# A change to a kernel

A Trainium2 kernel in Tile. Each change is traced through the code before it is run; then its result is given, and at the end why.

## The inputs

From the reference program:

~~~python
D_MODEL = 1024
BATCH = 1
SEQ = 512
DEPTH = 2
CTX_LEN = 256
GRID_W = 64
HG_WIDTH = D_MODEL // 2
HG_DIM = 128
HG_HEADS = HG_WIDTH // HG_DIM
CHUNK = 64
DA_WIDTH = D_MODEL // 4
DA_HEADS = 4
DA_V = DA_WIDTH // DA_HEADS
DA_QK = DA_V // 2
DA_QK_WIDTH = DA_HEADS * 2 * DA_QK
Q_BLOCK = 128
ROPE_THETA = 10000.0
ROPE_AXIS_DIM = DA_QK // 2
FT_WIDTH = D_MODEL // 4
FT_GROUPS = 4
MIX_WIDTH = HG_WIDTH + DA_WIDTH + FT_WIDTH
IN_SPLITS = (HG_WIDTH, HG_WIDTH, HG_WIDTH, HG_WIDTH, HG_WIDTH, DA_QK_WIDTH, DA_QK_WIDTH, DA_WIDTH, FT_WIDTH)
IN_WIDTH = sum(IN_SPLITS)
FF_HIDDEN = ((8 * D_MODEL // 3 + 255) // 256) * 256
N_MOD = 6
EPS = 1e-6
kernel_name = "hymba_style_hgrn2_diffattn_fnet_dit"
_drawn_inputs = setup_inputs
def setup_inputs(seed: int = 0) -> dict:
    key = jax.random.key(seed)
    ks = jax.random.split(key, 15)
    f32 = jnp.float32
    nrm = lambda k, s: jax.random.normal(k, s, f32)
    return {
        "x": nrm(ks[0], (BATCH, SEQ, D_MODEL)),
        "c": nrm(ks[1], (BATCH, D_MODEL)),
        "ctx": nrm(ks[2], (BATCH, CTX_LEN, D_MODEL)),
        "c_ctx": nrm(ks[3], (D_MODEL,)),
        "w_mod": nrm(ks[4], (DEPTH, D_MODEL, N_MOD * D_MODEL)) * (0.5 * D_MODEL ** -0.5),
        "b_mod": nrm(ks[5], (DEPTH, N_MOD * D_MODEL)) * 0.01,
        "norm_g": 1.0 + 0.02 * nrm(ks[6], (DEPTH, 4, D_MODEL)),
        "w_in": nrm(ks[7], (DEPTH, D_MODEL, IN_WIDTH)) * D_MODEL ** -0.5,
        "w_out": nrm(ks[8], (DEPTH, MIX_WIDTH, D_MODEL)) * MIX_WIDTH ** -0.5,
        "hg_lb_logits": 0.1 * nrm(ks[9], (2, DEPTH, HG_WIDTH)),
        "hg_onorm": 1.0 + 0.02 * nrm(ks[10], (DEPTH, HG_DIM)),
        "da_lambda": 0.1 * nrm(ks[11], (DEPTH, 4, DA_QK)),
        "da_subln": 1.0 + 0.02 * nrm(ks[12], (DEPTH, DA_V)),
        "w_ffn_in": nrm(ks[13], (DEPTH, D_MODEL, 2 * FF_HIDDEN)) * D_MODEL ** -0.5,
        "w_ffn_out": nrm(ks[14], (DEPTH, FF_HIDDEN, D_MODEL)) * FF_HIDDEN ** -0.5,
    }
def setup_inputs(seed=0):
    import zlib
    import numpy as np
    out = dict(_drawn_inputs(seed))
    spreads = {}
    factors = {'norm_g': 3.05, 'hg_lb_logits': 8.0, 'hg_onorm': 8.0, 'da_subln': 8.0}
    for name, (base, spread) in spreads.items():
        noise = np.random.default_rng([zlib.crc32(name.encode()), seed]).standard_normal(out[name].shape)
        drawn = base * np.exp(spread * noise) if base else spread * noise
        out[name] = __import__('jax').numpy.asarray(drawn.astype(out[name].dtype))
    for name, factor in factors.items():
        out[name] = (out[name] * factor).astype(out[name].dtype)
    return out
~~~

## The kernel

This version passes the check below. Parts that the changes do not touch are left out, as marked.

~~~python
import math
from contextlib import ExitStack
import numpy as np
import concourse.bass as bass
import concourse.tile as tile
from concourse import mybir
F32 = mybir.dt.float32
F32R = mybir.dt.float32r
U8 = mybir.dt.uint8
AF = mybir.ActivationFunctionType
ALU = mybir.AluOpType
AX = mybir.AxisListType
D = 1024
SEQ = 512
CTX = 256
T = SEQ + CTX
NT = T // 128
NTC = CTX // 128
DEPTH = 2
FF = 2816
NFF = FF // 128
EPS = 1e-6
QSCALE = 32 ** -0.5
GRID_W = 64
NW, NR = 5, 3
# ... lines 26 to 32 left out
def lam_init(l):
    return 0.8 - 0.6 * math.exp(-0.3 * l)
# ... lines 35 to 50 left out
        self.st2 = self.take(12)
        self.sto = self.take(24)
        self.sta = self.take(24)
        self.mh = self.take(24)
        self.sm = self.take(32)
        self.u = self.take(576)
        self.km = self.take(512)
        self.end = self.o
    def take(self, n):
        r = self.o
        self.o += n
        return r
class Clock:
    LAT = {'pe': 250, 'ac': 200, 'dv': 150, 'po': 100, 'dma': 1150}
    def __init__(self):
        self.t = dict.fromkeys(('pe', 'ac', 'dv', 'po', 'dma'), 0.0)
        self.w, self.rd, self.bank, self.known = {}, {}, {}, {}
        self.last = 0.0
    def cells(self, ap):
        dims = [(d[0], d[1]) for d in ap.ap]
        key = (ap.tensor.name, ap.offset, tuple(dims))
        if key not in self.known:
            ps = dims[0][0]
            starts, width = [ap.offset % ps if ps else ap.offset], 1
            for st, n in dims[1:]:
                if st >= 64 and n <= 16:
                    starts = [o + st * i for o in starts for i in range(n)]
                else:
                    width += st * (n - 1)
            idx = np.unique(np.concatenate([np.arange(o, o + width) for o in starts]))
            self.known[key] = (ap.tensor.name, idx)
        return self.known[key]
    def of(self, table, name):
        if name not in table:
            table[name] = np.zeros(1 << 16)
        return table[name]
    def op(self, eng, cost, outs, ins, extra=0.0, waw=True):
        start, lat = self.t[eng], self.LAT[eng]
        banks = set()
        for aps, out in ((ins, False), (outs, True)):
            for ap in aps:
                name, idx = self.cells(ap)
                if name.startswith('P_') or name == 'P':
                    banks |= {int(i) for i in set(idx // 512)}
                    continue
                if waw or not out:
                    start = max(start, self.of(self.w, name)[idx].max() + lat)
                if out:
                    start = max(start, self.of(self.rd, name)[idx].max() + lat)
        for b in banks:
            for e, v in self.bank.get(b, {}).items():
                if e != eng:
                    start = max(start, v + lat)
        self.t[eng] = start + cost
        done = start + cost + extra
        for ap in ins:
            name, idx = self.cells(ap)
            r = self.of(self.rd, name)
            r[idx] = np.maximum(r[idx], done)
        for ap in outs:
            name, idx = self.cells(ap)
            self.of(self.w, name)[idx] = done
        for b in banks:
            self.bank.setdefault(b, {})[eng] = done
        if eng != 'pe':
            self.last = max(self.last, done + self.LAT['pe'])
    def free(self, b):
        return max([v for e, v in self.bank.get(b, {}).items() if e != 'pe'], default=0.0) + self.LAT['pe']
    def written(self, ap):
        name, idx = self.cells(ap)
        return float(self.of(self.w, name)[idx].max()) + self.LAT['pe']
class Builder:
    def __init__(self, tc, ctx, ins, out):
        self.tc, self.nc, self.ins, self.out = tc, tc.nc, ins, out
        nc = self.nc
        gp = ctx.enter_context(tc.tile_pool(name="arena", bufs=1))
        pp = ctx.enter_context(tc.tile_pool(name="psum", bufs=1, space=bass.MemoryType.PSUM))
        self.L = Layout()
        self.gp = gp
        cuts = [A0, A0 + 6144, B0, B0 + 6144, C0, VB, X0, W0, RAW0, self.L.end]
        self.reg = [[a, b, None, None] for a, b in zip(cuts, cuts[1:])]
        for i, k in enumerate('rrfffffrf'):
            self.mode(i, k)
        self.M = gp.tile([128, 7, 128], U8, name="M")
        self.P = pp.tile([128, 4096], F32, name="P")
        p0 = self.P[:, 0:1]
        self.pt, self.poff, self.pps = p0.tensor, p0.offset, p0.ap[0][0]
        self.sides = []
        self.ck = Clock()
        self.ready = {}
        self.have, self.gated = set(), set()
    def mode(self, i, k):
        a, b, _, old = self.reg[i]
        if old != k:
            t = self.gp.tile([128, b - a], F32, tag=f"reg{i}", name=f"reg{i}{k}")
            self.reg[i] = [a, b, t, k]
    def find(self, off):
        for a, b, t, _ in self.reg:
            if a <= off < b:
                return a, b, t
    def S(self, off, n):
        a, b, t = self.find(off)
        assert off + n <= b
        return t[:, off - a:off - a + n]
    def V(self, off, *dims, p0=0, np_=128):
        a, b, t = self.find(off)
        t0 = t[:, off - a:off - a + 1]
        ps = t0.ap[0][0]
        return bass.AP(t0.tensor, t0.offset + p0 * ps, [[ps, np_]] + [list(d) for d in dims])
    def B(self, b, n=512, o=0):
        return self.P[:, b * 512 + o:b * 512 + o + n]
    def W(self, o, n):
        return self.P[:, o:o + n]
    def PV(self, b, o, *dims):
        return bass.AP(self.pt, self.poff + b * 512 + o, [[self.pps, 128]] + [list(d) for d in dims])
    @staticmethod
    def r(ap):
        return ap.bitcast(F32R)
    @staticmethod
    def cols(ap):
        n = 1
        for d in ap.shape[1:]:
            n *= d
        return n
    @property
    def now(self):
        return self.ck.t['pe']
    def mm(self, out, lhsT, rhs, start=True, stop=True):
        n, m = self.cols(rhs), self.cols(lhsT)
        if rhs.dtype == F32R:
            t = max(0.417 * n, 105)
        elif m == 32:
            t = 0.5 * n
        elif m == 64 and n == 64:
            t = 112
        else:
            t = 425 if n < 96 else max(215, 1.69 * n)
        self.ck.op('pe', t, [out], [lhsT, rhs])
        self.nc.tensor.matmul(out, lhsT, rhs, start=start, stop=stop)
    def mm3(self, out, lh, ll, rh, rl, start, stop):
        r = self.r
        self.mm(out, r(lh), r(rh), start, False)
        self.mm(out, r(lh), r(rl), False, False)
        self.mm(out, r(ll), r(rh), False, stop)
    def tr(self, out, in_):
        self.ck.op('pe', 107, [out], [in_])
        self.nc.tensor.transpose(out, in_, self.S(self.L.ident, 128))
    @staticmethod
    def aps(*xs):
        return [x for x in xs if x is not None and not isinstance(x, (int, float))]
    def act(self, out, in_, func=AF.Copy, **kw):
        acc = kw.get('accum_out')
        ps, sc = in_.tensor.name.startswith('P'), self.aps(kw.get('scale'), kw.get('bias'))
        self.ck.op('ac', (51 if ps else 93) + 0.833 * self.cols(in_) + 93 * (len(sc) + (acc is not None)),
                   self.aps(out, acc), [in_] + sc)
        self.nc.scalar.activation(out=out, in_=in_, func=func, **kw)
    def dve(self, n, outs, ins):
        self.ck.op('dv', 68 + 1.042 * n, outs, ins)
    def tt(self, out, a, b, op):
        self.dve(self.cols(out), [out], [a, b])
        self.nc.vector.tensor_tensor(out=out, in0=a, in1=b, op=op)
    def ts(self, out, a, s1, s2=None, op0=ALU.mult, op1=None):
        k, sc = 1.0 if a.tensor.name.startswith('P') else 0.5, self.aps(s1, s2)
        self.dve(self.cols(out) * k + 58 * len(sc), [out], [a] + sc)
        if op1 is None:
            self.nc.vector.tensor_scalar(out=out, in0=a, scalar1=s1, scalar2=None, op0=op0)
        else:
            self.nc.vector.tensor_scalar(out=out, in0=a, scalar1=s1, scalar2=s2, op0=op0, op1=op1)
    def stt(self, out, a, s, b, op0, op1):
        self.dve(self.cols(out) + 58 * (not isinstance(s, (int, float))), [out], self.aps(a, s, b))
        self.nc.vector.scalar_tensor_tensor(out=out, in0=a, scalar=s, in1=b, op0=op0, op1=op1)
    def copy(self, out, a):
        self.dve(self.cols(out) * (1.0 if a.tensor.name.startswith('P') else 0.5), [out], [a])
        self.nc.vector.tensor_copy(out, a)
    def pool(self, out, a, b, op, t=150):
        self.ck.op('po', t, [out], [a, b])
        self.nc.gpsimd.tensor_tensor(out=out, in0=a, in1=b, op=op)
    def dma(self, out, in_, q=None):
        sb = [x for x in (out, in_) if type(x.tensor).__name__ != 'DRamTensorHandle' and len(x.ap) and x.ap[0][0] >= 512]
        n = 1
        for d in out.shape:
            n *= d
        if q:
            self.ck.op('po', 1040, [], [in_])
            self.ck.t['dma'] = max(self.ck.t['dma'], self.ck.t['po'] + 650)
        dst = out in sb if False else any(x is out for x in sb)
        self.ck.op('dma', n / 90, [out] if dst else [], [x for x in sb if x is not out], 1000, q is None)
        (q or self.nc.sync).dma_start(out=out, in_=in_)
    def rsqrt_mean(self, dst, src, n, w):
        g, mh = self.nc.gpsimd, self.S(self.L.mh, w)
        self.ck.op('po', 160, [dst], [src])
        g.tensor_scalar(out=dst, in0=src, scalar1=1.0 / n, scalar2=EPS, op0=ALU.mult, op1=ALU.add)
        self.pool(dst, dst, mh, ALU.pow, 300 + 165 * w)
    def step(self, lane):
        self.ck.last = 0.0
        try:
            r = next(lane[0])
            self.ready[id(lane)] = r or self.ck.last
        except StopIteration:
            lane.pop(0)
    def due(self, any_=False):
        best = None
        for lane in self.sides:
            if lane:
                t = self.ready.get(id(lane), 0)
                if (any_ or t <= self.now) and (best is None or t < best[0]):
                    best = (t, lane)
        return best
    def step_any(self):
        t, lane = self.due(True)
        self.ck.t['pe'] = max(self.now, t)
        self.step(lane)
    def busy(self):
        return any(self.sides)
    def drive(self, main, drain=True):
        for c in main:
            if isinstance(c, float):
                while c > self.now:
                    b = self.due(True)
                    if b is None or b[0] >= c:
                        break
                    self.step_any()
                continue
            if callable(c):
                while not c():
                    assert self.busy(), "stuck"
                    self.step_any()
                continue
# ... lines 279 to 292 left out
    def build_seq(self):
        I = self.ins
        seq = []
        def w(a):
            seq.append((a, 'w'))
        def raw(a, tag):
            seq.append((a, tag))
        def mod(l, m):
            return [I['wmod'][l, m, p] for p in range(8)]
# ... lines 302 to 345 left out
        self.n_dma = self.n_proc = self.n_w = self.n_freed = 0
        self.extra, self.eager, self.pending, self.half = None, False, None, False
        self.slots = []
        self.n_hi = 0
    def pump(self, upto=-1):
        seq, go = self.seq, True
        while go:
            go = False
            if self.n_dma < len(seq) and self.slots:
                it = seq[self.n_dma]
# ... lines 356 to 375 left out
    def get(self):
        while self.seq[self.n_w][1] != 'w':
            self.n_w += 1
        k = self.n_w
        self.n_w += 1
        while k >= self.n_proc:
            self.pump(k)
            if k >= self.n_proc:
                self.more(force=True)
        assert k < self.n_proc, "stuck"
        return W0 + (self.seq[k][2] % NW) * 2048
    def done(self, n=1):
        self.n_freed += n
        self.pump()
        self.more(n)
    def get_raw(self, tag='g'):
        k = self.rq[tag].pop(0)
        while k >= self.n_dma:
            self.pump()
            if k >= self.n_dma:
                self.more(force=True)
        return self.seq[k][3]
    def done_raw(self, rw):
        self.slots.append((rw - RAW0) // 1024)
        self.pump()
    def extra_time(self):
        if self.pending is not None:
            return max([self.ck.written(self.S(o, 512)) for o in self.pending] + [self.ck.free(self.gb)] * self.half)
        busy = self.ck.t['dv'] - 300 if self.on_v else self.ck.free(self.gb)
        if self.half:
            return busy
        k = self.rq['g'][0]
        return max(self.ck.written(self.S(self.seq[k][3], 1024)), busy) if k < self.n_dma else None
    def extra_due(self):
        t = self.extra_time()
        return t is not None and t <= self.now
    def more(self, n=1, force=False):
        assert self.extra or not force, "stuck"
        while n and self.extra:
# ... lines 415 to 424 left out
    def gemv(self, mods, src, free, b, wr):
        L = self.L
        self.gb, self.on_v = b, False
        for l, m, nh in [(l, m, nh) for l, m in mods for nh in range(2)]:
            for p in range(4):
                rw = src()
                for q in range(2):
                    kc = 2 * p + q
                    j = kc % 4
                    self.mm(self.P[32 * j:32 * j + 32, b * 512:b * 512 + 512], self.S(L.condT + kc * 32, 32),
                            self.S(rw + q * 512, 512), kc < 4, kc >= 4)
                free(rw)
# ... lines 437 to 448 left out
            self.dve(32, [v], [p])
            self.nc.vector.tensor_reduce(out=v, in_=p, axis=AX.X, op=ALU.add)
            self.tt(v, v, self.V(L.bcol + (l * 6 + m) * 8 + 4 * nh, (1, 4), (0, 2)), ALU.add)
            if m % 3:
# ... lines 453 to 457 left out
    def gemv_v(self, mods, src, free, b, acc):
        L = self.L
        self.gb, self.on_v = b, True
        for l, m, nh in [(l, m, nh) for l, m in mods for nh in range(2)]:
            nc_ = 2 if l == 0 or m < 2 else 1
            for p in range(4):
                rw = src()
                for q in range(2):
# ... lines 466 to 472 left out
                    if q == 0:
                        self.half = True
                        yield
                        self.half = False
                free(rw)
                if p < 3:
# ... lines 479 to 482 left out
            for z in range(0, 4, n):
# ... lines 484 to 490 left out
                self.dve(512, [v], [p])
                self.nc.vector.tensor_reduce(out=v, in_=p, axis=AX.X, op=ALU.add)
            self.pending, self.half = None, False
            v = self.V(co + 8 * nh, (2, 4), (1, nc_))
            self.tt(v, v, self.V(L.bcol + (l * 6 + m) * 8 + 4 * nh, (1, 4), (0, nc_)), ALU.add)
# ... lines 496 to 501 left out
    def gate(self, l, m, goff, after=None):
        L = self.L
# ... lines 504 to 517 left out
    def norm(self, t, junk):
        L = self.L
        st, s1 = self.S(L.st + t, 1), self.S(L.st + 6 + t, 1)
        for nh, o in enumerate((st, s1)):
            self.act(self.S(junk, 512), self.S(X0 + t * 1024 + nh * 512, 512), AF.Square, accum_out=o)
        self.pool(st, st, s1, ALU.add)
        self.rsqrt_mean(st, st, D, 1)
    def normed(self, t):
        return self.ck.written(self.S(self.L.st + t, 1)) - 250
    def scaled(self, t, y):
        st, x = self.S(self.L.st + t, 1), X0 + t * 1024
        self.ts(self.S(y[0], 512), self.S(x, 512), st)
        self.act(self.S(y[1], 512), self.S(x + 512, 512), AF.Copy, scale=st)
    def turned(self, y):
        return max(self.ck.written(self.S(o, 512)) for o in y)
    def turn(self, y, b0, b1):
        bb = (b0, b1)
        for kc in range(8):
            self.tr(self.B(bb[kc // 4], 128, (kc % 4) * 128), self.S(y[kc // 4] + kc % 4 * 128, 128))
    def adaln(self, t, l, i, H, fulls, b0, b1, between=None):
        L = self.L
        c = 0 if t >= NTC else 1
        bb = (b0, b1)
        ca, cb = L.mod + (l * 6 + 3 * i + 1) * 16 + c, L.mod + (l * 6 + 3 * i) * 16 + c
        for hf in range(2):
            for q in range(4):
                kc = hf * 4 + q
                A, Bc = self.S(ca + 2 * kc, 1), self.S(cb + 2 * kc, 1)
                o, p = self.S(fulls[hf] + q * 128, 128), self.B(bb[hf], 128, q * 128)
                if hf == 0:
                    self.ts(o, p, A, Bc, ALU.mult, ALU.add)
                else:
                    self.act(o, p, AF.Identity, scale=A, bias=Bc)
        if between:
            between()
        for hf in (1, 0):
            f = self.V(fulls[hf], (128, 4), (1, 128))
            hi = self.V(H + hf * 4 * T + t * 128, (T, 4), (1, 128))
            lo = self.V(H + 8 * T + hf * 4 * T + t * 128, (T, 4), (1, 128))
            self.act(self.r(hi), f)
            self.tt(self.r(lo), f, hi, ALU.subtract)
    def bank(self):
        self.bk = (self.bk + 1) % self.nbk
        self.cur = self.bk0 + self.bk
        return self.cur
    def spare(self):
        return 3 if self.nbk == 2 and self.extra is None and not self.sides[2] else self.aux()
    def aux(self):
        return 13 - self.cur if self.nbk == 2 else 7
    def proj_f(self, H, segs, cb):
        w = self.get()
        for o, n in segs:
            b = self.bank()
            yield self.ck.free(b)
            for kc in range(8):
                self.mm3(self.B(b, n), self.S(w + kc * 128, 128), self.S(w + 1024 + kc * 128, 128),
                         self.S(H + kc * T + o, n), self.S(H + (8 + kc) * T + o, n), kc == 0, kc == 7)
                if kc % 2:
                    yield
            cb(b, o, n)
        self.done()
    def proj_t(self, H, tiles, npc, n, cb, ok=None):
        ws = []
        per = 8 // npc
        for i, t in enumerate(tiles):
            if ok:
                yield lambda: ok(t)
                yield self.ck.written(self.V(H + t * 128, (T, 16), (1, 128)))
            b = self.bank()
            yield self.ck.free(b)
            for kc in range(8):
                if kc // per == len(ws):
                    ws.append(self.get())
                w = ws[kc // per] + (kc % per) * n
                self.mm3(self.B(b, n), self.S(H + kc * T + t * 128, 128), self.S(H + (8 + kc) * T + t * 128, 128),
                         self.S(w, n), self.S(w + 1024, n), kc == 0, kc == 7)
                if i == len(tiles) - 1 and kc % per == per - 1:
                    self.done()
                if kc % 2:
                    yield
            cb(t, b)
    def oF(self, h):
        return self.RB + (h % 2) * 1536
    def oq(self, h):
        return self.RB + 9216 + (h % 2) * 768
    def oQP(self, h):
        return self.RB + 3072 + (h % 2) * 1536
    def oKS(self, h):
        return self.RB + 6144 + (h % 2) * 1536
    def osc(self, h, c):
        o = 128 * (c - self.c0)
        if self.l == 0:
            return X0 + (4608 if h % 2 == 0 else 3072) + o
        return (self.L.u if h % 2 == 0 else X0 + 1536) + o
    def gla_levels(self, h):
        while self.n_post < h - 1:
            yield
        L = self.L
        F, q, QP, KS = self.oF(h), self.oq(h), self.oQP(h), self.oKS(h)
        t0, nl = self.c0 * 128, T - self.c0 * 128
        KM = (X0 + 3840 if self.l == 0 else L.km) - t0
        chunks = list(range(2, NT)) if self.c0 else [0, 1, 2, 3, 4, 5]
        self.ts(self.S(KS, 2 * T), self.S(F, 2 * T), -1.0, 1.0, ALU.mult, ALU.add)
        self.tt(self.S(self.osc(h, self.c0), nl), self.S(KS + t0, nl), self.S(KS + T + t0, nl), ALU.add)
        self.tt(self.S(QP + t0, nl), self.S(q + t0, nl), self.S(F + T + t0, nl), ALU.mult)
        self.tt(self.S(QP + T + t0, nl), self.S(q + t0, nl), self.S(F + t0, nl), ALU.mult)
        def bks(lev):
            return (3 + lev % 2, 5, 256 * (lev % 2))
        def dst(lev, c, o=0, n=128):
            a, b, co = bks(lev)
            return self.B(a, n, (c - 2) * 128 + o) if c >= 2 else self.B(b, n, co + c * 128 + o)
        def groups(lev):
            a, b, co = bks(lev)
            return ([(0, 2, b, co)] if self.c0 == 0 else []) + [(2, 4, a, 0)]
        def mixed(s):
            nb0 = (T - t0) // (2 * s)
            self.act(self.V(KM + t0, (2 * s, nb0), (s, 2), (1, s)), self.V(KS + t0, (2 * s, nb0), (s + T, 2), (1, s)))
        yield
        for c in chunks:
            self.mm(dst(1, c), self.S(self.osc(h, c), 128), self.S(q + c * 128, 128))
        for c, n, b, co in groups(1):
            self.act(self.S(self.osc(h, c), n * 128), self.B(b, n * 128, co))
        mixed(1)
        yield
        tot = F
        for lev in range(7):
            s = 1 << lev
            nb = T // (2 * s)
            dims = ((2 * s, 64 // s), (s + T, 2), (1, s))
            for c in chunks:
                if lev == 6:
                    for hf in range(2):
                        o = dst(lev, c, 64 * (1 - hf), 64)
                        self.mm(o[64 * hf:64 * hf + 64], self.S(KS + T * hf + 128 * c + 64 * hf, 64),
                                self.S(QP + T * (1 - hf) + 128 * c + 64 * (1 - hf), 64))
                else:
                    self.mm(dst(lev, c), self.S(KM + 128 * c, 128), self.V(QP + 128 * c, *dims))
            b0 = t0 // (2 * s)
            bd = ((2 * s, nb), (1, s))
            bl = ((2 * s, nb - b0), (1, s))
            n1 = T // s
            def scores():
                for c, n, b, co in groups(lev):
                    mk = self.M[:, lev, :]
                    mk = bass.AP(mk.tensor, mk.offset, [list(mk.ap[0]), [0, n], [1, 128]])
                    o, i = self.V(self.osc(h, c), (128, n), (1, 128)), self.PV(b, co, (128, n), (1, 128))
                    self.dve(n * 128, [o], [o, i])
                    self.nc.vector.copy_predicated(o, mk, i)
            k0, k1 = self.V(KS, *bd), self.V(KS + T + s, *bd)
            self.tt(k0, k0, self.V(tot + 1, (2, nb), (0, s)), ALU.mult)
            self.tt(k1, k1, self.V(tot + n1, (2, nb), (0, s)), ALU.mult)
            if lev < 5:
                mixed(2 * s)
            q0, q1 = self.V(QP + t0, *bl), self.V(QP + T + s + t0, *bl)
            self.tt(q0, q0, self.V(tot + n1 + 2 * b0 + 1, (2, nb - b0), (0, s)), ALU.mult)
            self.tt(q1, q1, self.V(tot + 2 * b0, (2, nb - b0), (0, s)), ALU.mult)
            due = self.ck.last
            new = L.tot + 12 * (h % 2) if lev == 6 else (q if lev % 2 == 0 else F)
            self.tt(self.V(new, (nb, 2), (1, nb)), self.V(tot, (n1, 2), (2, nb)), self.V(tot + 1, (n1, 2), (2, nb)), ALU.mult)
            scores()
            tot = new
            yield due
        self.n_lev = h + 1
        self.sides[1].append(self.gla_post(h))
    def gla_post(self, h):
        L = self.L
        QP, KS, KT = self.oQP(h), self.oKS(h), self.RB + 10752
        tot = L.tot + 12 * (h % 2)
        fw = [0, 1, 2, 3, 4]
        bw = [1, 0, 5, 4, 3]
        def trs(b, lst, slot):
            for i, (d, c) in enumerate(lst):
                self.tr(self.B(b, 128, i * 128), self.S(KS + d * T + c * 128, 128))
            self.act(self.S(KT + slot * 128, len(lst) * 128), self.B(b, len(lst) * 128))
        trs(6, [(0, c) for c in fw[:4]], 0)
        trs(7, [(1, c) for c in bw[:4]], 5)
        yield
        trs(6, [(0, fw[4])], 4)
        trs(7, [(1, bw[4])], 9)
        yield
        def U(b, i, slot, c):
            self.mm(self.B(b, 128, i * 128), self.S(KT + slot * 128, 128), self.S(VB + c * 512 + h * 128, 128))
        def chain(b, i, n, c, d, idx):
            o = self.S(KS + (d * 5 + idx) * 128, 128)
            if idx == 0:
                self.act(o, self.B(b, 128, i * 128))
            else:
                self.stt(o, self.S(KS + (d * 5 + idx - 1) * 128, 128), self.S(tot + d * 6 + c, 1),
                         self.B(b, 128, i * 128), ALU.mult, ALU.add)
        for i in range(4):
            U(6, i, i, fw[i])
        for i in range(4):
            U(7, i, 5 + i, bw[i])
        for i in range(4):
            chain(6, i, 4, fw[i], 0, i)
            chain(7, i, 4, bw[i], 1, i)
        yield
        U(6, 0, 4, fw[4])
        U(7, 0, 9, bw[4])
        chain(6, 0, 4, fw[4], 0, 4)
        chain(7, 0, 4, bw[4], 1, 4)
        yield
        fs = {1: 0, 2: 1, 3: 2, 4: 3, 5: 4}
        bs = {0: 0, 5: 1, 4: 2, 3: 3, 2: 4}
        for c0, n, b in [(2, 4, 6)] + ([(0, 2, 7)] if self.c0 == 0 else []):
            for c in range(c0, c0 + n):
                o = self.B(b, 128, (c - c0) * 128)
                v = self.S(VB + c * 512 + h * 128, 128)
                ops = [(self.S(self.osc(h, c), 128), v)]
                if c in fs:
                    ops.append((self.S(QP + T + c * 128, 128), self.S(KS + fs[c] * 128, 128)))
                if c in bs:
                    ops.append((self.S(QP + c * 128, 128), self.S(KS + (5 + bs[c]) * 128, 128)))
                for i, (a, bb) in enumerate(ops):
                    self.mm(o, a, bb, i == 0, i == len(ops) - 1)
            self.act(self.V(OB + c0 * 512 + h * 128, (512, n), (1, 128)), self.PV(b, 0, (128, n), (1, 128)))
            for c in range(c0, c0 + n):
                self.act(self.S(KT + (c % 4) * 128, 128), self.B(b, 128, (c - c0) * 128), AF.Square,
                         accum_out=self.S(L.sto + c * 4 + h, 1))
            yield
        self.n_post = h + 1
        z, n = self.c0 * 4 + h, NT - self.c0
        v = self.V(L.sto + z, (4, n))
        self.rsqrt_mean(v, v, 4 * 128, n)
    def hl(self, b):
        return VB + 1536 * (b % 2)
    def prep(self, b):
        L = self.L
# ... lines 746 to 749 left out
        p = self.aux()
        self.mm(self.B(p), self.S(perm, 128), x)
        ro = [self.V(rope, (1, 8), (0, 64)), self.V(rope + 8, (0, 8), (1, 64)),
              self.V(rope + 72, (1, 8), (0, 64)), self.V(rope + 80, (0, 8), (1, 64))]
# ... lines 754 to 766 left out
    def stk(self, isq):
        return self.RB + 3072 * isq
    def stack(self, b):
        isq, hl = b % 2, self.hl(b)
        o0 = CTX if isq and self.l else 0
        n = T - o0
        for blk, part in enumerate((0, 0, 1) if isq else (0, 1, 0)):
            src = self.S(hl + T * part + o0, n)
            dst = self.V(self.stk(isq) + o0, (T, 4), (1, n), p0=32 * blk, np_=32)
            self.dma(self.r(dst), self.r(src), self.nc.gpsimd)
    def attention(self):
        L, RB, l = self.L, self.RB, self.l
        ATO, PR, WT = RB + 10752, RB + 6144, RB + 9216
# ... lines 780 to 783 left out
        def keys(t):
            return (T, 6) if t >= NTC else (CTX, 2)
        def sm(i, k):
            return self.S(L.sm + (i % 2) * 8 + k, 1)
        def rec(i, m):
            return self.S(L.sm + 16 + 2 * (i % 8) + m, 1)
        def pr(i, m):
            return PR + (i % 2) * 1536 + m * 768
        def scores(i):
            j, t, hh = units[i]
            nk, _ = keys(t)
            ks, qs = self.stk(0), self.stk(1)
            base[1] = 1024 if self.extra is None else 768
            for m in range(2):
                hm = 2 * hh + m
                qa = self.r(self.S(qs + hm * T + t * 128, 128)[:96])
                n0 = min(nk, 512 if base[m] % 512 == 0 else 256)
                for o, w in ((0, n0), (n0, nk - n0)):
                    if w:
                        self.mm(self.W(base[m] + o, w), qa, self.r(self.S(ks + hm * T + o, w)[:96]))
        def top(i):
            nk, _ = keys(units[i][1])
            for m in range(2):
                x = self.W(base[m], nk)
                self.dve(nk, [sm(i, 2 + m)], [x])
                self.nc.vector.tensor_reduce(out=sm(i, 2 + m), in_=x, axis=AX.X, op=ALU.min)
        def soft(i):
            nk, _ = keys(units[i][1])
            for m in range(2):
                self.act(self.S(pr(i, m), nk), self.W(base[m], nk), AF.Exp, scale=-1.0, bias=sm(i, 2 + m), accum_out=sm(i, 4 + m))
        def weights(u):
            j, t, hh = units[u]
            nk, kt = keys(t)
            o, l2 = self.S(L.sm + 16 + 2 * (u % 8), 2), self.S(L.sm + (u % 2) * 8 + 4, 2)
            self.dve(2, [o], [l2])
            self.nc.vector.reciprocal(out=o, in_=l2)
            self.stt(sm(u, 6), sm(u, 4), rec(u, 1), self.S(L.lam + l, 1), ALU.mult, ALU.mult)
            p0, p1 = self.S(pr(u, 0), nk), self.S(pr(u, 1), nk)
            self.stt(p0, p1, sm(u, 6), p0, ALU.mult, ALU.add)
        def transposes(u):
            j, t, hh = units[u]
            nk, kt = keys(t)
            for k in range(kt):
                self.tr(self.B(4, 128, k * 128), self.S(pr(u, 0) + k * 128, 128))
        def transposed(u):
            j, t, hh = units[u]
            nk, kt = keys(t)
            wt = WT + (u % 2) * 768
            self.act(self.S(wt, min(nk, 512)), self.B(4, min(nk, 512)))
            if nk == T:
                self.copy(self.S(wt + 512, 256), self.B(5, 256))
        def values(u):
# ... lines 836 to 838 left out
            for k in range(kt):
                self.mm(o, self.S(WT + (u % 2) * 768 + k * 128, 128),
                        self.S(X0 + k * 256 + j * 128, 128), k == 0, k == kt - 1)
            a = ATO + t * 256 + j * 128
# ... lines 843 to 850 left out
        def finish():
            while pend:
                t = pend.pop(0)
                a = self.V(ATO + t * 256, (64, 4), (1, 64))
                self.pool(a, a, self.V(L.sta + t * 4, (1, 4), (0, 64)), ALU.mult, 520)
                self.att.add(t)
        def restack():
            for b in (2, 3):
                self.stack(b)
            self.mode(5, 'f')
            self.sides[1].append(self.gate(l, 2, VB, self.ck.written(self.S(self.stk(1), 3072))))
        stacked = False
        for j in range(2):
            while self.n_prep < 2 + 2 * j:
# ... lines 865 to 893 left out
    def mixer(self):
        l, H, RB, L = self.l, self.H, self.RB, self.L
        LAT, CTXS = (CTX, SEQ), (0, CTX)
# ... lines 897 to 908 left out
        def fproj(j):
            return self.proj_f(H, segl, lambda b, o, n: self.act(self.S(ut + j * us + o - uo, n), self.B(b, n)))
# ... lines 911 to 915 left out
            def zc(d):
                def cb(b, o, n):
                    f = self.S(F + d * T + o, n)
                    self.act(f, self.B(b, n), AF.Tanh, scale=0.5)
                    if l:
                        self.ts(f, f, self.S(L.oml + d * 4 + h, 1), self.S(L.lb + d * 4 + h, 1), ALU.mult, ALU.add)
                    else:
                        self.ts(f, f, 0.5, 0.5, ALU.mult, ALU.add)
                return cb
            def qc(b, o, n):
                f = self.S(q + o, n)
                self.act(f, self.B(b, n), AF.Tanh, scale=0.5)
                self.stt(f, f, 1.0, self.B(b, n), ALU.add, ALU.mult)
# ... lines 929 to 936 left out
        def gcb(t, b):
            g = self.S(L.u, 512)
            self.act(g, self.B(b), AF.Tanh, scale=0.5)
            self.stt(g, g, 1.0, self.B(b), ALU.add, ALU.mult)
            for h in range(4):
                o = self.S(OB + t * 512 + h * 128, 128)
                self.stt(o, o, self.S(L.sto + t * 4 + h, 1), self.S(L.u + h * 128, 128), ALU.mult, ALU.mult)
# ... lines 944 to 955 left out
            def kcb(bk, o, n):
                while self.n_prep < b:
                    self.step(self.lane)
                sc = -QSCALE if b % 2 else 1.0
                if o:
                    self.act(self.S(L.km, n), self.B(bk, n), AF.Copy, scale=sc)
                else:
                    hi, lo = self.S(self.hl(b), n), self.S(self.hl(b) + T, n)
                    self.act(self.r(hi), self.B(bk, n), AF.Copy, scale=sc)
                    self.stt(self.r(lo), self.B(bk, n), sc, hi, ALU.mult, ALU.subtract)
# ... lines 966 to 980 left out
    def rest(self):
        while self.extra:
            yield self.extra_time() or (lambda: not self.extra or self.extra_time() or not self.busy())
            if self.extra:
                self.more(force=True)
        self.eager = False
    def fnet(self, ut, us):
        l, L = self.l, self.L
        self.cur = None
        AB = [X0 + 3072 + 512 * t for t in range(6)] if l == 0 else [0, 0, X0 + 1536, self.RB + 10752, L.km, L.u]
        for t in range(self.c0, NT):
# ... lines 992 to 994 left out
            for j in range(2):
                self.mm(self.B(b, 256, j * 256), self.V(ut + j * us + o - self.c0 * 128, (2, 128)), self.S(L.cd, 256))
            self.act(self.S(AB[t], 512), self.B(b))
            yield
        self.yT, self.ys = (X0 + 1536, T) if l == 0 else (ut, SEQ)
        yo = self.c0 * 128
        def halves(j, o, n):
            y, odd = self.yT + j * self.ys + o - yo, self.S(AB[NTC + j], n)
            self.act(odd, self.B(6 + j, n, n))
            self.tt(self.S(y, n), self.B(6 + j, n), odd, ALU.add)
            self.tt(self.S(y + n, n), self.B(6 + j, n), odd, ALU.subtract)
        for p in range(2):
            rw = self.get_raw('d')
            for q in range(2):
                t = NTC + 2 * p + q
                for j in range(2):
                    for cs in range(2):
                        self.mm(self.B(6 + j, 256, 256 * p), self.S(AB[t] + j * 256 + cs * 128, 128),
                                self.S(rw + q * 512 + cs * 256, 256), q + cs == 0, q + cs == 2)
                    if p and q:
# ... lines 1015 to 1017 left out
        if l == 0:
            yield max(self.ck.free(6), self.ck.free(7))
            rw = self.get_raw('d')
            for j in range(2):
                for t in range(2):
                    for cs in range(2):
                        self.mm(self.B(6 + j, 128, 128 * t), self.S(AB[t] + j * 256 + cs * 128, 128),
                                self.S(rw + t * 256 + cs * 128, 128), cs == 0, cs == 1)
                halves(j, 0, 128)
                yield
            self.done_raw(rw)
    def mix(self, t, c0, n, src, w, sc, b):
        H = self.H
        for c in range(n):
            self.tr(self.B(b, 128, c * 128), self.S(src + t * w + c * 128, 128))
        p = self.PV(b, 0, (128, n), (1, 128))
        hi = self.V(H + c0 * T + t * 128, (T, n), (1, 128))
        lo = self.V(H + (8 + c0) * T + t * 128, (T, n), (1, 128))
        self.act(self.r(hi), p, AF.Copy, scale=sc)
        self.stt(self.r(lo), p, sc, hi, ALU.mult, ALU.subtract)
    def split_yT(self, j):
        H = self.H
        o, n = self.c0 * 128, T - self.c0 * 128
        y = self.S(self.yT + self.ys * j, n)
        hi, lo = self.S(H + (6 + j) * T + o, n), self.S(H + (14 + j) * T + o, n)
        self.act(self.r(hi), y)
        self.pool(self.r(lo), y, hi, ALU.subtract, 1.9 * n)
# ... lines 1045 to 1055 left out
        def attw():
            return float(self.ck.written(self.S(self.RB + 10752 + tiles[len(mixed)] * 256, 256)))
        def mixa():
            t = tiles[len(mixed)]
            self.mix(t, 4, 2, self.RB + 10752, 256, self.S(L.snc + l, 1), self.spare())
            mixed.append(t)
# ... lines 1062 to 1104 left out
    def wout_fin(self, t, b):
        L = self.L
# ... lines 1107 to 1109 left out
        self.act(self.S(junk, 512), self.B(b), AF.Square, accum_out=s1)
# ... lines 1111 to 1120 left out
    def wout_norm(self, t, junk):
        yield self.ck.written(self.S(X0 + t * 1024 + 512, 512)) - 250
        self.norm(t, junk)
        yield self.normed(t)
        y = self.L.km, OB + t * 512
        self.scaled(t, y)
        self.sides[1].append(self.wout_ada(t, y))
        yield self.now
    def wout_ada(self, t, y):
        yield self.turned(y)
        self.turn(y, 6, 7)
        yield self.now
        self.adaln(t, self.l, 1, self.RB, (self.L.u, OB + t * 512), 6, 7)
        self.ada.add(t)
    def ffn(self):
# ... lines 1136 to 1139 left out
        YA = [C0 + 1024 * k for k in (1, 2, 4, 5, 3, 0)]
# ... lines 1141 to 1166 left out
        def ready(o, n):
            return lambda: all(t in self.ada for t in range(o // 128, (o + n) // 128))
# ... lines 1169 to 1194 left out
                self.sides[1].append(self.gate(l, 5, G5))
            if last:
                while self.extra:
                    self.more(force=True)
                self.nbk = 6 if l else 5
                yield lambda: not self.sides[1]
            ws = []
            for t in tiles:
                y = YA[t]
                for nh in range(2):
                    b = self.bank()
                    for i in range(g):
                        if i == len(ws):
                            ws.append(self.get())
                        self.mm3(self.B(b), self.S(A + i * 1536 + t * 128, 128), self.S(A + i * 1536 + 768 + t * 128, 128),
                                 self.S(ws[i] + nh * 512, 512), self.S(ws[i] + 1024 + nh * 512, 512), i == 0, i == g - 1)
                        if t == tiles[-1] and nh:
                            self.done()
                        if i % 2:
                            yield
                    yh = self.S(y + nh * 512, 512)
                    if gi == 0:
                        self.act(yh, self.B(b))
                    else:
                        self.tt(yh, yh, self.B(b), ALU.add)
                    if last:
                        self.act(self.S(TS + 2048, 512), yh, AF.Square, accum_out=self.S(L.st2 + 6 * nh + t, 1))
                        if nh:
                            self.tt(yh, yh, self.S(G5 + (t < NTC) * 1024 + nh * 512, 512), ALU.mult)
                        else:
                            self.pool(yh, yh, self.S(G5 + (t < NTC) * 1024 + nh * 512, 512), ALU.mult, 1000)
                if last:
                    ss, s1 = self.S(L.st2 + t, 1), self.S(L.st2 + 6 + t, 1)
                    self.pool(ss, ss, s1, ALU.add)
                    self.rsqrt_mean(ss, ss, D, 1)
                    self.sides[0].append(self.ffn_fin(t, y, G5, TS, l, self.RB))
                elif t % 2:
                    self.more()
    def ffn_fin(self, t, yo, G5, TS, l, H):
        L = self.L
        c = 0 if t >= NTC else 1
        ss, s1 = self.S(L.st2 + t, 1), self.S(L.st2 + 6 + t, 1)
        yield self.ck.written(ss)
        for nh in range(2):
            y, x = self.S(yo + nh * 512, 512), self.S(X0 + t * 1024 + nh * 512, 512)
            self.stt(x, y, ss, x, ALU.mult, ALU.add)
            if l:
                self.dma(self.out[(t - NTC) * 128:(t - NTC + 1) * 128, nh * 512:(nh + 1) * 512], x)
        if l == 0:
            self.sides[2].append(self.ffn_norm(t, TS, H))
        yield self.now
    def ffn_norm(self, t, TS, H):
        yield self.ck.written(self.S(X0 + t * 1024 + 512, 512)) - 250
        self.norm(t, TS)
        yield self.normed(t)
        y = TS + 512, TS + 2560
        self.scaled(t, y)
        self.sides[1].append(self.ffn_ada(t, TS, y, H))
        yield self.now
    def ffn_ada(self, t, TS, y, H):
        yield self.turned(y)
        self.turn(y, 6, 7)
        yield self.now
        self.adaln(t, 1, 0, H, (TS + 1024, TS + 1536), 6, 7)
        self.h1.add(t)
    def start(self):
        L, I, nc = self.L, self.ins, self.nc
        self.dma(self.S(L.u, 16), I['cond'])
        ring = [B0 + 1024 * k for k in range(8)] + [C0 + 1024 * k for k in range(6)]
        todo = [(m, p) for m in range(2) for p in range(8)]
        nd = 0
        def load(_=None):
            nonlocal nd
            if nd < 16:
                m, p = todo[nd]
                self.dma(self.S(ring[nd % 14], 1024), I['wmod'][0, m, p])
                nd += 1
        def xin(*ts):
            for t in ts:
                self.dma(self.S(X0 + t * 1024, 1024), I['xin'][t])
        for _ in range(4):
            load()
        self.dma(self.S(L.bcol, 96), I['bcol'])
        self.dma(self.S(L.gcol, 64), I['gcol'])
        self.dma(self.S(L.ident, 128), I['ident'])
        xin(2)
        for _ in range(10):
            load()
        nc.gpsimd.memset(self.S(L.mh, 24), -0.5)
        nc.vector.memset(self.S(L.condT, 256), 0.0)
        self.act(self.V(L.condT, (32, 8), (1, 2)), self.V(L.u, (2, 8), (1, 2)), AF.Silu)
        nu = 0
        def src():
            nonlocal nu
            nu += 1
            return ring[(nu - 1) % 14]
        self.h1 = set()
        def tile_(t):
            tp, b = B0 + 8192 + 2048 * (t % 2), 4 + 2 * (t % 2)
            if t != 2:
                yield self.ck.written(self.S(X0 + t * 1024, 1024)) - 250
            self.norm(t, tp)
            yield self.normed(t)
            y = tp, tp + 512
            self.scaled(t, y)
            yield self.turned(y)
            self.turn(y, b, b + 1)
            yield self.now
            self.adaln(t, 0, 0, self.H, (tp + 1024, tp + 1536), b, b + 1, (lambda: self.pump(0)) if t == 2 else None)
            self.h1.add(t)
        gens = {t: tile_(t) for t in range(NT)}
        gs = [self.gemv([(0, m)], src, load, m, lambda: L.km) for m in range(2)]
        for _ in range(4):
            next(gs[0])
        self.slots = [0, 1]
        self.pump()
        xin(3)
        self.slots = [2]
        self.pump()
        xin(4)
        for _ in gs[0]:
            pass
        for _ in range(3):
            next(gs[1])
        for _ in range(3):
            next(gens[2])
        for _ in gs[1]:
            pass
        self.act(self.r(self.S(W0, 1024)), self.S(self.seq[0][3], 1024))
        self.n_hi = 1
        next(gens[2], None)
        yield
        xin(5, 0, 1)
        for t in (3, 4, 5, 0, 1):
            self.sides[t % 2].append(gens[t])
        self.sides[2].append(self.columns())
    def columns(self):
        L, I, nc = self.L, self.ins, self.nc
        t, mk = B0, B0 + 1024
        la = t + 32
        yield
        self.dma(self.S(L.cd, 256), I['cd'])
        self.dma(self.S(mk, 896), I['masks'])
        self.dma(self.S(L.onc, 2), I['onc'])
        self.dma(self.S(L.snc, 2), I['snc'])
        self.dma(self.S(t, 16), I['lbc'])
        dl = I['da_lambda']
        self.dma(self.S(la, 256), bass.AP(dl.tensor, dl.offset, [[0, 128], [1, 256]]))
        yield
        while len(self.h1) < 6:
            yield self.now + 500
        nc.vector.tensor_copy(self.M.rearrange("p a b -> p (a b)"), self.S(mk, 896))
        for l in range(DEPTH):
            self.ts(self.S(L.snc + l, 1), self.S(L.snc + l, 1), 1.0 - lam_init(l))
        a0, a1 = self.S(t, 8), self.S(t + 8, 8)
        m = self.S(t + 16, 8)
        self.tt(m, a0, a1, ALU.max)
        self.tt(a0, a0, m, ALU.subtract)
        self.tt(a1, a1, m, ALU.subtract)
        self.tt(self.V(la + 256, (32, 4), (1, 32)), self.V(la, (64, 4), (1, 32)), self.V(la + 32, (64, 4), (1, 32)), ALU.mult)
        nc.vector.tensor_reduce(out=self.S(la + 384, 4), in_=self.V(la + 256, (32, 4), (1, 32)), axis=AX.X, op=ALU.add)
        self.act(self.S(t, 16), self.S(t, 16), AF.Exp)
        self.act(self.S(la + 384, 4), self.S(la + 384, 4), AF.Exp)
        self.tt(m, a0, a1, ALU.add)
        nc.vector.reciprocal(out=m, in_=m)
        self.tt(a0, a0, m, ALU.mult)
        self.tt(a1, a1, m, ALU.mult)
        lb = self.S(L.lb, 8)
        self.tt(lb, a0, a1, ALU.add)
        self.tt(lb, lb, a0, ALU.subtract)
        self.ts(self.S(L.oml, 8), lb, -0.5, 0.5, ALU.mult, ALU.add)
        self.tt(lb, lb, self.S(L.oml, 8), ALU.add)
        self.ts(self.S(L.onc, 2), self.S(L.onc, 2), 0.25)
        for l in range(DEPTH):
            o = self.S(L.lam + l, 1)
            self.tt(o, self.S(la + 385 + 2 * l, 1), self.S(la + 384 + 2 * l, 1), ALU.subtract)
            self.ts(o, o, -lam_init(l), op0=ALU.add)
        self.consts_done = True
        yield
    def run(self):
        self.build_seq()
# ... lines 1376 to 1378 left out
        self.l = 0
        self.consts_done = False
        self.drive(self.start(), drain=False)
        for l in range(DEPTH):
            self.l = l
# ... lines 1384 to 1386 left out
            self.att = set()
            self.drive(self.mixer(), drain=False)
            self.drive(self.wout(), drain=False)
            self.drive(self.ffn(), drain=l == DEPTH - 1)
VB, OB = C0 + 3072, C0
def consts():
# ... lines 1393 to 1416 left out
    def big(n):
        a = np.arange(n).reshape(n // 256, 128, 2).transpose(2, 0, 1)
        w = 2 * np.pi * ((a[..., None] * np.arange(n // 2)) % n) / n
        return np.stack([np.cos(w), -np.sin(w)], 3).reshape(2, n // 256, 128, n) / math.sqrt(n)
    pcs = list(big(SEQ).transpose(0, 2, 1, 3).reshape(2, 128, 1024))
    pcs.append(np.tile(big(CTX).transpose(2, 0, 1, 3).reshape(128, 512), (1, 2)))
# ... lines 1423 to 1440 left out
    def F(w):
        n = w.shape[2] // 128
        return w.reshape(2, 8, 128, n, 128).transpose(0, 3, 2, 1, 4).reshape(2, n, 128, 1024)
    def TM(w, kc):
        return w.reshape(2, 8 // kc, kc, 128, 1024 // kc).transpose(0, 1, 3, 2, 4).reshape(2, 8 // kc, 128, 1024)
# ... lines 1446 to 1457 left out
def build(arrays):
    import concourse.bacc as bacc
    nc = bacc.Bacc("TRN2", target_bir_lowering=False, num_devices=1)
    ins = {k: nc.dram_tensor(f"in_{k}", v.shape, mybir.dt.from_np(v.dtype), kind="ExternalInput").ap() for k, v in arrays.items()}
    out = nc.dram_tensor("out_0", (SEQ, D), F32, kind="ExternalOutput").ap()
    with tile.TileContext(nc) as tc, ExitStack() as ctx:
        with tc.manual_schedule():
            Builder(tc, ctx, ins, out).run()
    return nc
def kernel(**inputs):
    from concourse.bass_utils import run_bass_kernel_spmd
    arrays = lay_out(**{k: np.asarray(v) for k, v in inputs.items()})
    nc = build(arrays)
    r = run_bass_kernel_spmd(nc, [{f"in_{k}": v for k, v in arrays.items()}], core_ids=[0])
    return r.results[0]["out_0"].reshape(1, SEQ, D)
~~~

## The check

Each version is built for the chip and then run in the instruction-level simulator with its race detector on. The run must end, and the outputs must be finite and agree with the reference within bounds. A version can fail by a data race, a semaphore race, a deadlock, NaN or inf, wrong values, a read of memory that it has not written, or a refusal by the build. The simulator fills memory that was never written with NaN and refuses most reads of bytes that still belong to an earlier tile. Tile gives a tile its slot at its first write; tiles of one tag take their slots in the order in which the code first writes them, while other ready work may be reordered; a deadlock over slots is found when the kernel is built.

## Change 1, to the kernel above

~~~diff
--- before.py
+++ after.py
@@ -138,6 +138,7 @@
         self.sides = []
         self.ck = Clock()
         self.ready = {}
+        self.narrow = False
         self.have, self.gated = set(), set()
     def mode(self, i, k):
         a, b, _, old = self.reg[i]
@@ -182,10 +183,11 @@
         elif m == 32:
             t = 0.5 * n
         elif m == 64 and n == 64:
-            t = 112
+            t = 56
         else:
             t = 425 if n < 96 else max(215, 1.69 * n)
-        self.ck.op('pe', t, [out], [lhsT, rhs])
+        self.ck.op('pe', t + 150 * ((m < 128) != self.narrow), [out], [lhsT, rhs])
+        self.narrow = m < 128
         self.nc.tensor.matmul(out, lhsT, rhs, start=start, stop=stop)
     def mm3(self, out, lh, ll, rh, rl, start, stop):
         r = self.r
@@ -634,7 +636,8 @@
             self.act(self.V(KM + t0, (2 * s, nb0), (s, 2), (1, s)), self.V(KS + t0, (2 * s, nb0), (s + T, 2), (1, s)))
         yield
         for c in chunks:
-            self.mm(dst(1, c), self.S(self.osc(h, c), 128), self.S(q + c * 128, 128))
+            for hf in (0, 64):
+                self.mm(dst(1, c, hf, 64)[hf:hf + 64], self.S(self.osc(h, c) + hf, 64), self.S(q + c * 128 + hf, 64))
         for c, n, b, co in groups(1):
             self.act(self.S(self.osc(h, c), n * 128), self.B(b, n * 128, co))
         mixed(1)
@@ -643,7 +646,7 @@
         for lev in range(7):
             s = 1 << lev
             nb = T // (2 * s)
-            dims = ((2 * s, 64 // s), (s + T, 2), (1, s))
+            dims = ((2 * s, 32 // s), (s + T, 2), (1, s))
             for c in chunks:
                 if lev == 6:
                     for hf in range(2):
@@ -651,7 +654,8 @@
                         self.mm(o[64 * hf:64 * hf + 64], self.S(KS + T * hf + 128 * c + 64 * hf, 64),
                                 self.S(QP + T * (1 - hf) + 128 * c + 64 * (1 - hf), 64))
                 else:
-                    self.mm(dst(lev, c), self.S(KM + 128 * c, 128), self.V(QP + 128 * c, *dims))
+                    for hf in (0, 64):
+                        self.mm(dst(lev, c, hf, 64)[hf:hf + 64], self.S(KM + 128 * c + hf, 64), self.V(QP + 128 * c + hf, *dims))
             b0 = t0 // (2 * s)
             bd = ((2 * s, nb), (1, s))
             bl = ((2 * s, nb - b0), (1, s))
@@ -1282,6 +1286,7 @@
             load()
         nc.gpsimd.memset(self.S(L.mh, 24), -0.5)
         nc.vector.memset(self.S(L.condT, 256), 0.0)
+        nc.vector.memset(self.W(3 * 512, 3 * 512), 0.0)
         self.act(self.V(L.condT, (32, 8), (1, 2)), self.V(L.u, (2, 8), (1, 2)), AF.Silu)
         nu = 0
         def src():
~~~

### Trace

1. The diff, hunk by hunk.
- Hunk 1 adds `self.narrow = False`, a Python flag.
- Hunk 2 alters the cost model in `mm` (112 to 56, plus 150 on a width switch). It touches `ck.t['pe']` and so the emission order of the side lanes.
- Hunk 3 splits the first score matmul of `gla_levels` into two 64x64 matmuls per chunk, in PSUM banks 4 and 5.
- Hunk 4 halves the block count in `dims`.
- Hunk 5 splits the matmuls of levels 0 to 5 in the same way, in banks 3, 4 and 5.
- Hunk 6 adds a VectorE memset of PSUM columns 1536 to 3071, banks 3 to 5.

2. Shapes in hunk 3. For c=2, `dst(1, 2, 0, 64)[0:64]` is bank 4, columns 0..63, partitions 0..63; hf=64 gives columns 64..127, partitions 64..127. `lhsT` is [128, 64] and `rhs` is [128, 64], both starting at partition 0. The output starts at partition 0 or 64. The Trainium skill, page "TensorE: Matmul & The Clock Gate", allows a column tile at those starts and ties it to the output's start partition. For c=5 the columns are 384..511; for c=0 and c=1, bank 5 columns 256..511. All ranges lie inside their banks.

3. Flags and collisions. Each call keeps `start=True, stop=True`, so each overwrites its own block. The Trainium skill, page "PSUM — Partial Sum Buffer", says a first matmul clears bits and leaves data alone, and that different column tiles may share a bank on disjoint partitions. Both halves contract over all 128 rows, so no two row tiles meet in a bank. No accumulation group is open here.

4. `dims` in hunks 4 and 5. At lev 0, s=1: ((2,32),(T+1,2),(1,1)) gives 64 columns covering tokens hf..hf+63. At lev 3, s=8: ((16,4),(8+T,2),(1,8)) gives 64. At lev 5, s=32: ((64,1),(32+T,2),(1,32)) gives 64. Column order inside each half equals the old order. For c=5, hf=64, lev 5 the last element is QP+704+32+768+31 = QP+1535, the end of the 1536 region. At lev 6 `32 // 64` is 0, but that branch never uses `dims`. The diagonal 64x64 blocks hold the same values as before.

5. Which entries are no longer written? The off-diagonal blocks: partitions 0..63 x columns 64..127, and partitions 64..127 x columns 0..63, of each chunk. Two readers cover them:
- `self.act(self.S(self.osc(h, c), n * 128), self.B(b, n * 128, co))` copies everything, unmasked.
- `copy_predicated(o, mk, i)` copies under `self.M[:, lev, :]`.
In the old code the unmasked copy also put unwanted products into every off-diagonal entry of `osc`, since only the main diagonal of (k_f+k_b)·q is wanted. Levels 0 to 6 then replace them. A pair i≠j belongs to exactly one level, the highest differing bit. Levels 0 to 5 pair tokens inside blocks of 2s ≤ 64. Level 6 writes `dst(6, c, 64*(1-hf), 64)[64*hf:64*hf+64]`, exactly the two off-diagonal blocks. The mask lines in `consts` are left out. The printed lev-6 branch computes nothing except those blocks, and the lower-level `dims` interleave QP halves only within 2s blocks. So stale bytes enter `osc` and are replaced at level 6 before `gla_post` reads `osc` as `lhsT`.

6. Are those stale bytes written and finite? First trip, l=0, h=0: the act reads bank 4 columns 0..511 and bank 5 columns 256..511. Level 0 reads bank 3 columns 0..511 and bank 5 columns 0..255. All lie in `W(1536, 1536)`, which the memset covers on all 128 partitions in `start`, emitted before any `gla_levels`. `P` is one tile with no second name, so no byte belongs to an earlier tile. Later occupants include `turn` in banks 4 and 5 (`b = 4 + 2 * (t % 2)`), projections, attention scores at `base`, the `transposes` in banks 4 and 5, and the previous head's level 6. All are finite fp32 results. Between the act and level 6, no arithmetic touches `osc`: the only accesses are predicated copies. An act Copy of finite values stays finite. No NaN source appears.

7. Does the first matmul still read `osc` before the act overwrites it? All twelve (l=0) or eight (l=1) matmuls are emitted before the `for c, n, b, co in groups(1)` loop. The act on group (0,2) overwrites `osc` of chunks 0 and 1 and needs their matmul results, so it follows those reads. The order is that of the dataflow, which Tile tracks.

8. The memset as an operand. VectorE may write PSUM with a 4-byte dtype, and `P` is F32. It spans three banks, 1536 elements in a unit step. The Trainium skill, page "Advanced Engine Details and Errata", states multi-bank reads in one instruction; for writes it gives no bank limit for VectorE beyond dtype and alignment, the one-bank limit being a matmul rule. Positive support: the partition's 16 KiB are contiguous in the address map, and the access stays inside the row of `P`. Its VectorE neighbour before is the `condT` memset, on different memory. The next PE writes are `gemv` into banks 0 and 1, outside the range, and `turn(y, 4, 5)` for t=2, a write after write on the same tile that Tile orders. Since VectorE leaves the written-bits alone and those writers are transposes or start with `start=True`, the zero seed changes no sum.

9. The clock change. It shifts when `due` picks a lane, so emission order differs. Can a lane now write banks 3 to 5 between a level's matmul and `scores()`? There is no `yield` between them, nor between hunk 3's matmuls and the act, so each pair is emitted whole. Logical order elsewhere is held by counters: `while self.n_post < h - 1`, `self.n_prep`, `self.ada`, `len(self.h1) < 6`. A foreign write between levels only changes finite stale bytes. The rest of `drive`, `mixer`, `more` and `pump` is left out, so whether every interleaving is guarded is not traced. `gemv` matmuls (m=32) also gain the 150, only at switches.

10. Weighing. No fault is certain. The riskiest new access is the unmasked act over PSUM blocks that the split matmuls skip; `nc.vector.memset(self.W(3 * 512, 3 * 512), 0.0)` closes it for the first trip, and the lev-6 branch replaces the values. The remaining possibilities, in order met, are a build objection to the wide PSUM memset, then wrong values from a reordered side lane. The forecast is a pass.

Verdict before the run: it passes the check (chance of passing: 82 in 100).

### Result

The version passed the check. It also gave the right result on a Trainium2 chip.

## Why change 1 passed

A near version read memory that it had not written, or went out of bounds:

~~~text
RuntimeError: Attempt to read data for psum tensor P_73 (id: 1) accessed memory that's partially uninitialized
~~~

From that version to this one:

~~~diff
--- before.py
+++ after.py
@@ -1287,4 +1287,5 @@
         nc.gpsimd.memset(self.S(L.mh, 24), -0.5)
         nc.vector.memset(self.S(L.condT, 256), 0.0)
+        nc.vector.memset(self.W(3 * 512, 3 * 512), 0.0)
         self.act(self.V(L.condT, (32, 8), (1, 2)), self.V(L.u, (2, 8), (1, 2)), AF.Silu)
         nu = 0
~~~

The split matmuls write only the diagonal 64x64 blocks of each chunk, but their readers span whole 128x128 chunks. Before the change, one full matmul per chunk wrote every byte read at the first scores and at levels 0 to 5; at level 6 the diagonal blocks read were left over from earlier levels.

The deciding rule is the check's: a version can fail by a read of memory that it has not written. The near version lacks `nc.vector.memset(self.W(3 * 512, 3 * 512), 0.0)` and stopped on a "partially uninitialized" read of `P_73`.

The message names no instruction. The likely read is `copy_predicated(o, mk, i)` at level 0 of the first head. There `bks(0)` gives bank 3, and `i` covers columns 0..511 on all 128 partitions, of which the split matmuls write half. Banks 4 and 5 were already filled in `start` by `self.turn(y, b, b + 1)` with `b = 4` for t=2: eight transposes of 128 columns each. Whether bank 3 has an earlier writer depends on lines left out, such as those that first set `bk0` and `nbk`.

The memset covers columns 1536..3071, bank 3 among them. Values stay right because stale off-diagonal entries that the unmasked act copies into `osc` are replaced at level 6, which computes exactly those blocks; the masks are not printed. The near version on the chip: not run. The skipped blocks are likely masked off at level 0 and harmless there.

The trace in hindsight. Step 6 decided it: it listed the level 0 read of bank 3 and showed the memset covering it.

Step 10 likely credited the wrong access: "the unmasked act ... closes it for the first trip". That act reads bank 4 columns 0..511 and bank 5 columns 256..511, where `turn` for t=2 overwrites the zeros before `gla_levels`. The read that likely needs the memset is `copy_predicated` on bank 3.

Step 5 rested on the unprinted masks, and step 9 on `drive`, `mixer`, `more` and `pump`. The passing check and the chip run settle both for these inputs, along with the doubt over the three-bank memset.

To carry over. When a matmul is narrowed to part of a PSUM block, list every reader that still spans the whole block, predicated copies included, and find for each bank the earlier write that covers the skipped bytes on the first trip.
